# A change to a kernel

A Trainium2 kernel in raw Bass. Each change is traced through the code before it is run; then its result is given, and at the end why.

## The inputs

From the reference program:

~~~python
D_MODEL = 1024
BATCH = 1
SEQ = 512
DEPTH = 2
DEC_BATCH = 8
DEC_SEQ = 16
PAST_LEN = 256
CHUNK = 64
Q_BLOCK = 128
EPS = 1e-6
FOX_HEADS = 6
FOX_DIM = 64
FOX_W = FOX_HEADS * FOX_DIM
DSA_HEADS = 4
DSA_DIM = 64
DSA_W = DSA_HEADS * DSA_DIM
IDX_HEADS = 8
IDX_DIM = 32
TOPK_MAX = 256
MLA_HEADS = 6
MLA_Q_LORA = 256
MLA_KV_LORA = 128
MLA_NOPE = 64
MLA_ROPE = 32
MLA_V = 64
MLA_W = MLA_HEADS * MLA_V
ROPE_THETA = 10000.0
REL_BUCKETS = 32
REL_MAX_DIST = 128
D_FF = -(-8 * D_MODEL // (3 * 256)) * 256
IN_SPLITS = (FOX_W, FOX_W, FOX_W, FOX_HEADS,
             DSA_W, DSA_DIM, DSA_DIM, IDX_HEADS * IDX_DIM, IDX_DIM, IDX_HEADS,
             MLA_Q_LORA, MLA_KV_LORA, MLA_ROPE)
D_IN = sum(IN_SPLITS)
kernel_name = 'hybrid_streaming_encoder_step'
~~~

The reference program's inputs, by name, type and shape:

~~~text
x_prompt: float32 [1, 512, 1024]
x_sample: float32 [8, 16, 1024]
cache_fox_k: float32 [2, 8, 256, 6, 64]
cache_fox_v: float32 [2, 8, 256, 6, 64]
cache_fox_logf: float32 [2, 8, 256, 6]
cache_dsa_k: float32 [2, 8, 256, 64]
cache_dsa_v: float32 [2, 8, 256, 64]
cache_idx_k: float32 [2, 8, 256, 32]
cache_mla_ckv: float32 [2, 8, 256, 128]
cache_mla_kpe: float32 [2, 8, 256, 32]
rel_bias: float32 [32, 4]
norm_mix: float32 [2, 1024]
w_in: float32 [2, 1024, 2254]
fox_gq: float32 [2, 64]
fox_gk: float32 [2, 64]
fox_bf: float32 [2, 6]
dsa_gq: float32 [2, 64]
dsa_gk: float32 [2, 64]
idx_gk: float32 [2, 32]
mla_gqa: float32 [2, 256]
mla_wqb: float32 [2, 256, 576]
mla_gqn: float32 [2, 64]
mla_gqr: float32 [2, 32]
mla_gkv: float32 [2, 128]
mla_gkr: float32 [2, 32]
mla_wkvb: float32 [2, 128, 768]
mla_gkn: float32 [2, 64]
w_fox_out: float32 [2, 384, 1024]
w_dsa_out: float32 [2, 256, 1024]
w_mla_out: float32 [2, 384, 1024]
w_gate: float32 [2, 1024, 3072]
w_o: float32 [2, 1024, 1024]
norm_ffn: float32 [2, 1024]
w_ffn_in: float32 [2, 1024, 5632]
w_ffn_out: float32 [2, 2816, 1024]
~~~

## The kernel

This version passes the check below. Parts that the changes do not touch are left out, as marked.

~~~python
from contextlib import ExitStack
import concourse.bass as bass
from concourse import mybir
F32 = mybir.dt.float32
F32R = mybir.dt.float32r
BF16 = mybir.dt.bfloat16
ALU = mybir.AluOpType
ACT = mybir.ActivationFunctionType
AX = mybir.AxisListType
P = 128
D, DEPTH, SEQ, DECB, DECT, PAST = 1024, 2, 512, 8, 16, 256
FH, DH, MH, IH = 6, 4, 6, 8
HD, IDM, ROPE = 64, 32, 32
QL, KVL = 256, 128
DFF = 2816
TT = (SEQ + DECB * DECT) // P
# ... lines 17 to 68 left out
for _n, _w in (("ident", P), ("ones", P), ("tri", P), ("btri", P), ("suffix", P), ("fchunk", P), ("fdec", P), ("delta", DECT), ("bsel", DECB), ("cos", TT * ROPE),
# ... lines 70 to 75 left out
for _n, _w in (("eye", P), ("causal", P), ("chunk", P), ("mfox", 240), ("mall", 240), ("rsel", DECB * HD), ("gsel", FH * P), ("fsel", 4 * FH * DECT)):
# ... lines 77 to 81 left out
for _n, _w in (("gqa", QL), ("gkv", KVL), ("gkr", ROPE), ("gqr", ROPE), ("fgk", HD), ("dgk", HD),
               ("igk", IDM), ("fbf", FH)):
# ... lines 84 to 86 left out
FOX_ITEMS = [("fox", 2 * p + e, t) for p in range(FH // 2) for t in range(PT_TILES) for e in range(2)] + [("foxs", None, b) for b in range(DECB)]
MLA_ITEMS = [("mla", 2 * p + e, t) for p in range(MH // 2) for t in range(PT_TILES) for e in range(2)] + [("mlas", None, b) for b in range(DECB)]
DSA_ITEMS = [("dsa", h, t) for t in range(PT_TILES) for h in range(DH)] + [("dsas", None, b) for b in range(DECB)]
I_FOX, I_MLA, I_DSA = 0, len(FOX_ITEMS), len(FOX_ITEMS) + len(MLA_ITEMS)
ALL_ITEMS = FOX_ITEMS + MLA_ITEMS + DSA_ITEMS
N_ITEMS = len(ALL_ITEMS)
I_FOXS, I_MLAS, I_DSAS = I_MLA - DECB, I_DSA - DECB, N_ITEMS - DECB
# ... lines 94 to 96 left out
SIDE = [[] for _ in range(N_ITEMS + 6)]
for _b in range(DECB):
    SIDE[I_FOXS + 5 + _b].append(("foxs_out", _b))
# ... lines 100 to 103 left out
    SIDE[I_FOXS - 2 + _b].append(("foxs", _b))
    SIDE[I_DSAS - 2 + _b].append(("dsas_keys", _b))
for _t in range(TT):
    SIDE[I_FOXS + 2 + _t].append(("mla_turn", _t))
    SIDE[I_FOXS + 1 + _t].append(("mla_norm", _t))
    SIDE[I_FOXS + _t].append(("mla_expand", _t))
    SIDE[I_FOXS - 1 + _t].append(("mla_latent", _t))
# ... lines 111 to 117 left out
_ORDER = ("index_sum", "foxs_out", "mlas_out", "dsas_out", "mla_streams", "mla_turn", "mla_absorb", "mla_norm", "mlas_norm", "mla_expand", "mlas_keys", "mla_latent",
# ... lines 119 to 121 left out
_JOBS_OF = {"foxs_out": 1, "mlas_out": 1, "dsas_out": 1, "mla_streams": 1, "mla_turn": 4, "mla_absorb": 2, "mla_expand": 4, "mlas_keys": 2, "mla_latent": 1,
            "index": 1}
JOB, JOBS = {}, 0
DSA_ORDER = [TT - 1] + list(range(PT_TILES))
for _part, _jobs in ([(("dsa", _t), 2) for _t in DSA_ORDER] + [(("gate_sums", 0), 2), (("gate_past", 0), 1), (("weights", 0), 1)]
                     + [_part for _b in range(DECB) for _part in
                        [(("fox", _b - 2), 2)] * (0 <= _b - 2 < TT)]
                     + [(_p, 3 if _p == ("mla_expand", TT - 1) else _JOBS_OF[_p[0]]) for _side in SIDE for _p in _side if _p[0] in _JOBS_OF]):
    JOB[_part] = JOBS
# ... lines 131 to 136 left out
for _n, _item in enumerate(ALL_ITEMS):
    _sum += GATE_WEIGHT[_item[0]]
    while (len(GATE_AT) + 1 - GATE_FIRST) * _total <= (GATE_HALVES - GATE_FIRST) * _sum:
        GATE_AT.append(_n - _n % 2 if _n < I_FOXS else _n + 1 - _n % 2 if I_MLA <= _n < I_MLAS - 4
# ... lines 141 to 148 left out
HOME = {
# ... lines 150 to 152 left out
    "zd": 14848, "logf": 15232, "qzr": 15360, "at_dsa": 15360, "qf": 16256, "kn_mla": 16256, "qn_mla": 17792,
    "qrope": 19328, "ropet": 22400, "onehot": 22912, "gst": 23936, "bkrep": 26496, "at_fox": 26496, "ikrep": 29056,
    "masks_f32": 25472, "sq_a": 34176, "sq_b": 36480, "v_dsa": 38016, "kpe": 39296, "kt": 39936, "xt13": 39936,
    "gnorm": 40960, "g1": 40960, "ff_act": 45056, "act": 47616, "kf": 47616, "g3": 48640, "rope_new": 52224,
    "qzm": 52736, "wz": 53760, "ktb0": 53760, "rope_past1": 55040, "ctb1": 57088, "g6": 56320, "p_d": 57856, "mv": 60032, "g7": 64000,
    "qt": 66176, "relu": 66176, "g4": 71680, "p_i": 71904, "wkv": 78464, "g2": 79360, "wqb": 81536,
# ... lines 159 to 165 stand in the diff
for _part, _w in ([(("dsa", _t), 6) for _t in range(TT)] + [(("fox", _t), 12) for _t in range(TT)]
                  + [(("latent", _t), 3) for _t in range(TT)]
                  + [(_p, {"mla_expand": 18, "mlas_keys": 12}[_p[0]]) for _side in SIDE for _p in _side
                     if _p[0] in ("mla_expand", "mlas_keys")]):
    ROOT[_part] = len(ROOT_WIDTHS)
    ROOT_WIDTHS.append(_w)
RSLOT = 4
class Signal:
    def __init__(self, sem, per_layer=0, credit=0):
        self.sem, self.per_layer, self.credit = sem, per_layer, credit
    def at(self, layer, n):
        return layer * self.per_layer + (self.credit + n)
def build_program(nc, io):
    ctx = ExitStack()
    with ctx:
        def sig(name, per_layer=0, credit=0):
            return Signal(ctx.enter_context(nc.semaphore(name)), per_layer, credit)
# ... lines 183 to 201 left out
        def home(name, shape, dt=F32, of=None, off=0):
            at = r_pool + HOME[of or name] + off
            width = 2 if dt == BF16 else 4
            for n in shape[1:]:
                width *= n
            assert at + width <= nc.sbuf_usable_end, name
            return place(name, shape, at, dt)
# ... lines 209 to 218 left out
        wx_lo = [home("wx_lo0", [P, 1024], F32R, "sx", 4096), home("wx_lo1", [P, 1024], F32R, "sums")]
# ... lines 220 to 231 left out
        w8 = place("w8", [P, DECB], r_w8)
        top8 = place("top8", [P, 8], r_w8 + 32)
        x_sb = home("x_sb", [P, TT, D])
# ... lines 235 to 248 left out
        w_sums = home("w_sums", [P, SUMS, 512], F32, "sums")
# ... lines 250 to 258 left out
        p_v = home("p_v", [P, TT, 390])
# ... lines 260 to 264 left out
        wkv = home("wkv", [P, MH, 2 * HD])
        probs = home("probs", [P, 3, 512])
        probs_t = home("probs_t", [P, 4, 512])
# ... lines 268 to 272 left out
        qf, kf = (home(n, [P, FH // 2, SEQ]) for n in ("qf", "kf"))
# ... lines 274 to 276 left out
        logf = home("logf", [P, TT, FH])
        lf_t = home("lf_t", [P, 4, TT, FH], F32, "logf", 128)
        qn_fox, kn_fox = (home(n, [P, FH // 2, P]) for n in ("qn_fox", "kn_fox"))
        qz = home("qz", [P, 2, FH // 2, 96])
        ktb = [home(f"ktb{k}", [P, FH // 2, PAST], F32, f"ktb{k // 2}", 3072 * (k % 2)) for k in range(4)]
        lf_past = home("lf_past", [P, 2, 2, 120])
        cum_past = home("cum_past", [120, 2 * PAST])
# ... lines 284 to 290 stand in the diff
        qa = home("qa", [P, 2, MH, MD])
        ka = home("ka", [P, 2, MH, MD])
        qa_new = home("qa_new", [P, MH * MD], F32, "qa", 2304)
        ka_new = home("ka_new", [P, MH * HD], F32, "ka", 2304)
        qt, kt = (home(n, [MD, FH, SEQ]) for n in ("qt", "kt"))
        mv = home("mv", [P, PT_TILES, MH, HD])
        av = home("av", [P, 2, P])
        olt = home("olt", [P, MH, P])
        ckv_new = home("ckv_new", [P, KVL])
        qn_mla, kn_mla = (home(n, [P, FH // 2, P]) for n in ("qn_mla", "kn_mla"))
        qrope = home("qrope", [ROPE, MH, P])
        rope_new = home("rope_new", [ROPE, P])
        rope_past = [home(f"rope_past{k}", [ROPE, PAST], F32, f"rope_past{k // 2}", 1024 * (k % 2)) for k in range(4)]
        ckvc = home("ckvc", [P, DECB, 2, KVL])
        lat_scores = home("lat_scores", [P, 3, 2, MH * DECT])
        wkt, q_lat = home("wkt", [P, MH // 2, KVL]), home("q_lat", [P, MH, P])
        ctb = [home(f"ctb{k}", [P, PAST], F32, f"ctb{k // 2}", 1024 * (k % 2)) for k in range(4)]
        qzm = home("qzm", [P, 2, MH // 2, 96])
# ... lines 309 to 315 left out
        pen = home("pen", [P, 1152])
        sdec = home("sdec", [P, PAD + PAST + P])
        iktb = home("iktb", [P, 2, PAST])
        relus = home("relus", [P, 4, PAST + P])
        wz = home("wz", [P, DECB, P])
# ... lines 321 to 325 left out
        dv_past = home("dv_past", [P, DECB, 2, HD])
        ktbd = [home(f"ktbd{k}", [P, DECB // 2, PAST]) for k in range(2)]
# ... lines 328 to 336 left out
        def pen_of(t, a, b):
            return pen[:, PEN_AT[t] + a:PEN_AT[t] + b]
# ... lines 339 to 366 left out
        it_scores, it_max, it_exp, it_sum, it_tr, it_pt, it_pv, it_out = (
            sig(n, N_ITEMS) for n in ("it_scores", "it_max", "it_exp", "it_sum", "it_tr", "it_pt", "it_pv", "it_out"))
        it_norm = sig("it_norm", NORMED[-1])
        tp_done, tp_out = sig("tp_done", JOBS), sig("tp_out", JOBS)
        dsa_ready, fox_ready, latent_ready = (sig(n, TT) for n in ("dsa_ready", "fox_ready", "latent_ready"))
# ... lines 372 to 378 stand in the diff
        dv_in, ktbd_in = sig("dv_in", 16), [sig(f"ktbd_in{k}", 16) for k in range(2)]
        qz_ready, qzm_ready, zd_ready = (sig(n, DECB) for n in ("qz_ready", "qzm_ready", "zd_ready"))
        zi_ready, weights_ready, wz_ready = sig("zi_ready", 1), sig("weights_ready", 1), sig("wz_ready", 1)
        ix_done, ix_relu, ix_dec = (sig(n, DECB) for n in ("ix_done", "ix_relu", "ix_dec"))
        ix_used, sdec_made = sig("ix_used", len(IX_JOBS)), sig("sdec_made", 1)
        pen_ready, bias_in = sig("pen_ready", PT_TILES), sig("bias_in", 16 * 3 * DH)
        store_fox, store_mla, store_dsa = sig("store_fox", 3 * STORED), sig("store_mla", 2 * STORED), sig("store_dsa", 3 * STORED)
        dve_tick, pe_tick, pool_tick, sp_tick = (sig(n) for n in ("dve_tick", "pe_tick", "pool_tick", "sp_tick"))
# ... lines 387 to 428 left out
        block = ctx.enter_context(nc.Block())
        def own_wait(eng, tick):
            eng.sem_inc(tick.sem, 1)
        @block.sync
        def _(sp):
# ... lines 434 to 438 left out
            sp.dma_start(x_sb[:, 0, :], x_rows[0]).then_inc(x0_in[0].sem, 16)
            sp.dma_start(consts[:, 0:P], io["consts"][:, 0:P]).then_inc(ident_in.sem, 16)
            sp.dma_start(x_sb[:, 1, :], x_rows[1]).then_inc(x0_in[1].sem, 16)
            for L in range(DEPTH):
                def chunk(c, slot, width=1024, layer=L):
                    sp.wait_ge(lo_made.sem, lo_made.at(layer, c - 1))
                    own_wait(sp, sp_tick)
# ... lines 446 to 449 left out
                if L == 0:
                    chunk(0, 0, 2 * GROUPS[0][1])
                    chunk(1, 1, 2 * GROUPS[0][1])
                    sp.dma_start(x_sb[:, 2, :], x_rows[2]).then_inc(x0_in[2].sem, 16)
                    for t in range(3, TT):
                        sp.dma_start(x_sb[:, t, :], x_rows[t]).then_inc(x0_in[t].sem, 16)
                    sp.dma_start(consts[:, P:NCONST], io["consts"][:, P:NCONST]).then_inc(const_in.sem, 16)
                def past(name, b):
                    return io["cache_" + name][L, b].rearrange("(j p) n -> p j n", p=P)
                def all_past(name):
                    return io["cache_" + name][L].rearrange("b (j p) n -> p b j n", p=P)
                for c in range(4 if L else 2, C_GATE):
# ... lines 462 to 465 left out
                    if c == 8:
                        sp.wait_ge(w_used.sem, w_used.at(L, 2))
                        own_wait(sp, sp_tick)
                        sp.dma_start(lf_past[:, :, :, :], io["cache_fox_logf"][L]).then_inc(lf_in.sem, 16)
# ... lines 470 to 472 left out
                    if c == 4:
                        if L == 0:
                            sp.wait_ge(tab_early.sem, 1)
                            own_wait(sp, sp_tick)
                            sp.wait_ge(tab_late.sem, 1)
                            own_wait(sp, sp_tick)
                            sp.dma_start(io["bias_rows"].rearrange("h p n -> p h n"), bvec[:, :, :]).then_inc(tab_saved.sem, 16)
                            sp.wait_ge(masks_made.sem, 1)
                            own_wait(sp, sp_tick)
                        sp.wait_ge(y_out.sem, y_out.at(L, 0))
                        own_wait(sp, sp_tick)
                        sp.dma_start(iktb[:, :, :], io["cache_idx_kt"][L]).then_inc(iktb_in.sem, 16)
# ... lines 485 to 487 left out
                own_wait(sp, sp_tick)
# ... lines 489 to 493 left out
                own_wait(sp, sp_tick)
                sp.wait_ge(lf_log.sem, lf_log.at(L, 3))
                own_wait(sp, sp_tick)
                for t in range(TT):
                    k = p_qk[:, t, FH * HD:2 * FH * HD].rearrange("p (h d) -> p h d", d=HD)
                    sp.dma_start(out_rows("fox_k", L, t), k).then_inc(store_fox.sem, 16)
                    sp.dma_start(out_rows("fox_v", L, t), p_v[:, t, 0:FH * HD].rearrange("p (h d) -> p h d", d=HD)).then_inc(store_fox.sem, 16)
                    sp.dma_start(out_rows("fox_logf", L, t), logf[:, t, :]).then_inc(store_fox.sem, 16)
                def gate_store(k):
                    m, half = divmod(k, 2)
                    sp.wait_ge(g_moved.sem, g_moved.at(L, k + 1))
                    own_wait(sp, sp_tick)
# ... lines 506 to 512 left out
                sp.wait_ge(latent_ready.sem, latent_ready.at(L, TT))
                own_wait(sp, sp_tick)
                for t in range(TT):
                    sp.dma_start(out_rows("mla_ckv", L, t), p_m[:, t, QL:QL + KVL]).then_inc(store_mla.sem, 16)
                    sp.dma_start(out_rows("mla_kpe", L, t), kpe[:, t, :]).then_inc(store_mla.sem, 16)
                def fox_keys(b):
# ... lines 519 to 525 stand in the diff
                    sp.dma_start(rope_past[b % 4][:, :], io["cache_mla_kpet"][L, :, b, :]).then_inc(rope_in[b % 4].sem, 16)
                def bias_tables():
                    rows = io["bias_rows"]
                    for h in range(DH):
                        at = lambda off, ap: bass.AP(tensor=rows.tensor, offset=h * P * NTOK + off, ap=ap)
                        sp.dma_start(bias[:, h, :], at(P - 1, [[NTOK - 1, P], [1, 512]])).then_inc(bias_in.sem, 16)
                        r = slice(h * DECT, (h + 1) * DECT)
                        sp.dma_start(biasd[r, 0:PAST], at(PAST - 1, [[NTOK - 1, DECT], [1, PAST]])).then_inc(bias_in.sem, 16)
                        sp.dma_start(biasd[r, PAST:PAST + P].rearrange("p (b t) -> p b t", t=DECT),
                                     at(SEQ - 1, [[NTOK - 1, DECT], [0, DECB], [1, DECT]])).then_inc(bias_in.sem, 16)
                def gates_back(n):
                    sp.dma_start(graw[n][:, :, :], io["gates"][n]).then_inc(g_in.sem, 16)
                for step in range(N_ITEMS + 2):
# ... lines 539 to 541 left out
                    if step == 6:
                        sp.wait_ge(store_dsa.sem, store_dsa.at(L, STORED * 3))
                        own_wait(sp, sp_tick)
                        sp.wait_ge(store_fox.sem, store_fox.at(L, STORED * 3))
                        own_wait(sp, sp_tick)
                        sp.wait_ge(store_mla.sem, store_mla.at(L, STORED * 2))
                        own_wait(sp, sp_tick)
                        sp.wait_ge(it_scores.sem, it_scores.at(L, 6))
                        own_wait(sp, sp_tick)
                        for b in range(4):
                            fox_keys(b)
# ... lines 553 to 568 stand in the diff
                        sp.wait_ge(it_max.sem, it_max.at(L, 39))
                        own_wait(sp, sp_tick)
                        for b in range(4):
                            latents(b)
                            rope_keys(b)
                        sp.dma_start(wkt[:, :, :], io["mla_wkvbt"][L]).then_inc(wkt_in.sem, 16)
                        sp.dma_start(ckvc[:, :, :, :], all_past("mla_ckv")).then_inc(ckvc_in.sem, 16)
                    b = step - (I_MLAS - 5)
                    if 4 <= b < DECB:
                        sp.wait_ge(tp_done.sem, tp_done.at(L, JOB["mlas_keys", b - 4] + 2))
                        own_wait(sp, sp_tick)
                        latents(b)
                    b = step - (I_MLAS - 2)
                    if 4 <= b < DECB:
                        sp.wait_ge(it_scores.sem, it_scores.at(L, I_MLAS + b - 3))
                        own_wait(sp, sp_tick)
                        rope_keys(b)
                    if step == 47:
                        sp.wait_ge(it_max.sem, it_max.at(L, 46))
                        own_wait(sp, sp_tick)
                        bias_tables()
                    if step == 71:
                        sp.wait_ge(it_max.sem, it_max.at(L, 70))
                        own_wait(sp, sp_tick)
                        sp.wait_ge(it_out.sem, it_out.at(L, 64))
                        own_wait(sp, sp_tick)
                        sp.dma_start(ktbd[0][:, :, :], io["cache_dsa_kt"][L, :, 0:4, :]).then_inc(ktbd_in[0].sem, 16)
                        sp.dma_start(dv_past[:, :, :, :], all_past("dsa_v")).then_inc(dv_in.sem, 16)
                    if step == 73:
                        sp.wait_ge(tp_out.sem, tp_out.at(L, JOB["mla_streams", 0] + 1))
                        own_wait(sp, sp_tick)
                        sp.dma_start(ktbd[1][:, :, :], io["cache_dsa_kt"][L, :, 4:8, :]).then_inc(ktbd_in[1].sem, 16)
                    if step == 73:
                        for half in range(2):
                            sp.wait_ge(g_out[half].sem, g_out[half].at(L, 16 * 3 * GATE_KEPT))
                            own_wait(sp, sp_tick)
                    if step in (73, 75, 77, 78, 79, 80):
                        sp.wait_ge(it_max.sem, it_max.at(L, step - 1))
                        own_wait(sp, sp_tick)
# ... lines 608 to 614 left out
                for n in range(KD - 2):
                    chunk(C_OUTS + 4 + n, n % 2)
                    if n == 1:
                        sp.wait_ge(y_used.sem, y_used.at(L, 9))
                        own_wait(sp, sp_tick)
                        if L:
                            sp.wait_ge(y_out.sem, y_out.at(L, 0))
                            own_wait(sp, sp_tick)
                    if n >= 1:
                        sp.dma_start(x_sb[:, n - 1, :], (y_rows if L else x_rows)[n - 1]).then_inc(x_in.sem, 16)
                sp.wait_ge(mix_ready.sem, mix_ready.at(L, KD))
                own_wait(sp, sp_tick)
# ... lines 627 to 629 left out
                def ff_chunk(c):
                    before = c - 4 if c >= C_FF + 6 else c - 2
                    if c < C_FF + 4 or c >= C_FF + 6:
                        sp.wait_ge(lo_made.sem, lo_made.at(L, MADE[before]))
                        own_wait(sp, sp_tick)
                    else:
                        sp.wait_ge(ln_tr.sem, ln_tr.at(L, 4 * TT))
                        own_wait(sp, sp_tick)
                    if before - before % 2 in FAST:
                        sp.wait_ge(sums_made.sem, sums_made.at(L, SUMS * (FAST.index(before - before % 2) + 1)))
                        own_wait(sp, sp_tick)
# ... lines 641 to 644 left out
                own_wait(sp, sp_tick)
# ... lines 646 to 650 left out
                for t in range(TT):
                    if L == DEPTH - 1 and t == TT - 1:
                        sp.wait_ge(x_added.sem, x_added.at(L, 7 * TT))
                        own_wait(sp, sp_tick)
                        sp.dma_start(y_rows[t][:, 0:512], x_sb[:, t, 0:512]).then_inc(y_out.sem, 16)
                    first = 512 if L == DEPTH - 1 and t == TT - 1 else 0
                    sp.wait_ge(x_added.sem, x_added.at(L, 7 * TT + t + 1))
                    own_wait(sp, sp_tick)
                    sp.dma_start(y_rows[t][:, first:D], x_sb[:, t, first:D]).then_inc(y_out.sem, 16)
            sp.wait_ge(y_out.sem, 16 * (TT * DEPTH + 1))
            sp.wait_ge(gnorm_in.sem, 16 * (2 * DEPTH + 1))
        @block.tensor
        def _(pe):
# ... lines 664 to 683 left out
            for L in range(DEPTH):
# ... lines 685 to 735 left out
                def column_tile(pair, c, w0, nk, x_pair):
                    for kk in range(nk):
                        for n, (w, x) in enumerate(w_of(c)):
                            for half in range(2):
                                mm = pe.matmul(ps[:, 2 * pair + half, 0:HALF],
# ... lines 741 to 744 left out
                def unread_products(n):
                    for _ in range(n):
# ... lines 747 to 778 left out
                def transposes(j, blocks):
# ... lines 780 to 784 left out
                    last.then_inc(tp_done.sem, 1)
                def block(a, n):
                    return bass.AP(tensor=a.tensor, offset=a.offset + n * P, ap=[list(a.ap[0]), [1, P]])
# ... lines 788 to 809 left out
                def scores(i):
# ... lines 811 to 815 left out
                    bank, past, new = i % 3, slice(0, PAST), slice(PAST, width)
# ... lines 817 to 820 left out
                    if i == I_MLA:
                        moved(JOB["mla_turn", TT - 1] + 4)
# ... lines 823 to 825 left out
                    elif kind in ("foxs", "mlas"):
# ... lines 827 to 837 left out
                        if kind == "mlas":
                            pe.matmul(ps[0:rows, bank, past], qzr[:, s, :], rope_past[t % 4][:, :], start=True, stop=False)
                            for m in range(2):
                                pe.matmul(ps[0:rows, bank, m * P:(m + 1) * P], lat_scores[:, t % 3, m, :], ident, start=False, stop=False)
                        q, spans = (qz, ((past, ktb[t % 4]), (new, kn_fox))) if kind == "foxs" else (qzm, ((new, kn_mla),))
                        for cols, keys in spans:
                            for pair in range(FH // 2):
                                r = slice(32 * pair, 32 * pair + 32)
                                pe.matmul(ps[r, bank, cols], q[:, s, pair, r], keys[:, pair, :], start=cols is past, stop=False)
                        if kind == "foxs":
                            pe.matmul(ps[0:rows, bank, past], msk("fsel", 96 * (t % 4), 96 * (t % 4) + 96, 120), gate_past[t // 4][:, :],
# ... lines 849 to 855 left out
                    else:
# ... lines 857 to 861 left out
                        pe.matmul(ps[0:rows, bank, past], zd[:, s, :], ktbd[t // 4][:, t % 4, :], start=True, stop=False)
# ... lines 863 to 865 left out
                def turn(i):
                    _, _, _, rows, blocks, _ = item_shape(i)
# ... lines 868 to 879 left out
                def pair_values(i):
                    kind, h, t, rows, blocks, _ = item_shape(i)
# ... lines 882 to 887 left out
                    for j in range(blocks):
                        for e in range(2):
                            v = {"fox": lambda: p_v[:, j, HD * (h - 1 + e):HD * (h + e)], "mla": lambda: mv[:, j, h - 1 + e, :],
                                 "dsa": lambda: v_dsa[:, j, :]}[kind]()
                            mm = pe.matmul(ps[HD * e:HD * e + HD, bank, 0:P], v, probs_t[:, (i - 1 + e) % 4, j * P:(j + 1) * P],
                                           start=j == 0, stop=j == blocks - 1)
                    mm.then_inc(it_pv.sem, 2)
                def values(i):
                    kind, h, t, rows, blocks, _ = item_shape(i)
# ... lines 897 to 900 left out
                    s, pt = t % 2, probs_t[:, i % 4, :]
                    if i == I_MLAS:
                        pe.wait_ge(cn_made.sem, cn_made.at(L, 1))
                        pe.wait_ge(ckvc_in.sem, ckvc_in.at(L, 16))
                    if i == I_DSAS:
                        pe.wait_ge(dv_in.sem, dv_in.at(L, 16))
                    pe.wait_ge(it_pt.sem, it_pt.at(L, i + 1))
                    pe.wait_ge(it_out.sem, it_out.at(L, i))
                    order = (2, 0, 1) if kind == "foxs" else range(blocks)
# ... lines 910 to 919 stand in the diff
                            c = ckvc[:, t, j, :] if j < 2 else ckv_new[:, :]
                            mm = pe.matmul(ps[0:96, 4, 0:KVL], pt[:, j * P:j * P + 96], c, start=first, stop=last)
                        if kind == "dsas":
                            v = dv_past[:, t, j, :] if j < 2 else v_dsa[:, TT - 1, :]
                            mm = pe.matmul(ps[0:rows, 4, 0:HD], pt[:, j * P:j * P + rows], v, start=first, stop=last)
                    mm.then_inc(it_pv.sem, 1)
                def beside(kind, n):
                    if (kind, n) not in JOB:
                        return
                    j, s = JOB[kind, n], n % 2
                    if kind == "index":
# ... lines 931 to 933 left out
                        pe.matmul(ps[:, bank, 0:(t + 1) * P], xt13[r, h // 4, t * P:(t + 1) * P],
                                  xt13[r, 2, 0:(t + 1) * P], start=True, stop=True).then_inc(tp_done.sem, 1)
                    if kind == "mla_latent":
                        pe.wait_ge(latent_ready.sem, latent_ready.at(L, n + 1))
                        transposes(j, [p_m[:, n, k * P:(k + 1) * P] for k in range(3)])
                    if kind == "mla_expand":
                        moved(JOB["mla_latent", n] + 1)
                        for half in range(2):
# ... lines 942 to 945 left out
                            mm.then_inc(tp_done.sem, 1)
                        for half in range(2 if n < PT_TILES else 1):
                            bank = bank_of(j + 2 + half)
                            pe.matmul(ps[:, bank, 0:384].rearrange("p (h d) -> p h d", h=MH), ct[:, s, 2, :],
                                      wkv[:, :, HD * half:HD * half + HD], start=True, stop=True).then_inc(tp_done.sem, 1)
                    if kind == "mla_turn":
# ... lines 952 to 956 left out
                        else:
                            transposes(j, [block(qa_new[:, :], pair) for pair in range(3)])
                            rope_cols = [qa_new[:, 384 + ROPE * h:384 + ROPE * h + ROPE] for h in range(MH)]
                            transposes(j + 1, rope_cols[0:4])
                            transposes(j + 2, rope_cols[4:6])
                            transposes(j + 3, [block(ka_new[:, :], pair) for pair in range(3)] + [kpe[:, TT - 1, :]])
                    if kind in ("foxs_out", "mlas_out", "dsas_out"):
                        i, rows = {"foxs_out": (I_FOXS, 96), "mlas_out": (I_MLAS, 96), "dsas_out": (I_DSAS, DH * DECT)}[kind]
                        pe.wait_ge(it_out.sem, it_out.at(L, i + n + 1))
                        transposes(j, [av[0:rows, s, :]])
                    if kind == "mla_streams":
                        moved(JOB["mlas_out", DECB - 1] + 1)
                        bank = bank_of(j)
                        for h in range(MH):
                            e, pair = h % 2, h // 2
                            mm = pe.matmul(ps[HD * e:HD * e + HD, bank, pair * P:(pair + 1) * P], wkv[:, h, HD:2 * HD], olt[:, h, :],
                                           start=True, stop=True)
                        mm.then_inc(tp_done.sem, 1)
                    if kind == "mlas_keys":
                        pe.wait_ge(ctb_in[n % 4].sem, ctb_in[n % 4].at(L, 16 * (n // 4 + 1)))
                        for m in range(2):
                            bank = bank_of(j + m)
                            pe.matmul(ps[:, bank, 0:384].rearrange("p (h d) -> p h d", h=MH), ctb[n % 4][:, m * P:(m + 1) * P],
                                      wkv[:, :, 0:HD], start=True, stop=True)
                            if n + m == 0:
                                moved(JOB["mla_absorb", 0] + 2)
                            pe.matmul(ps[:, bank, 384:384 + MH * DECT].rearrange("p (h t) -> p h t", h=MH), ctb[n % 4][:, m * P:(m + 1) * P],
                                      q_lat[:, :, DECT * n:DECT * n + DECT], start=True, stop=True).then_inc(tp_done.sem, 1)
                    if kind == "mla_absorb":
                        moved(JOB["mla_turn", TT - 1] + 4)
                        pe.wait_ge(wkt_in.sem, wkt_in.at(L, 16))
                        banks = [bank_of(j + e) for e in range(2)]
                        for pair in range(MH // 2):
                            for e in range(2):
                                r = slice(HD * e, HD * e + HD)
                                mm = pe.matmul(ps[:, banks[e], pair * P:(pair + 1) * P], wkt[r, pair, :], qn_mla[r, pair, :], start=True, stop=True)
                                if pair == MH // 2 - 1:
                                    mm.then_inc(tp_done.sem, 1)
# ... lines 995 to 997 left out
                for t in DSA_ORDER:
                    j = JOB["dsa", t]
                    transposes(j, [p_d[:, t, n * P:(n + 1) * P] for n in range(2)])
                    transposes(j + 1, [block(bkrep[:, t, :, :], 0), p_i[:, t, 0:P], p_i[:, t, P:2 * P], block(ikrep[:, t, :, :], 0)])
# ... lines 1002 to 1004 left out
                bank = bank_of(JOB["gate_sums", 0])
# ... lines 1006 to 1010 left out
                mm.then_inc(tp_done.sem, 1)
                bank = bank_of(JOB["gate_sums", 0] + 1)
                pe.matmul(ps[0:102, bank, 0:P], lfr[:, TT - 1, :], cst("btri"), start=True, stop=True).then_inc(tp_done.sem, 1)
                bank = bank_of(JOB["gate_past", 0])
                pe.wait_ge(lf_in.sem, lf_in.at(L, 16))
                for half in range(2):
                    at = PAST * half
                    pe.matmul(ps[0:120, bank, at:at + P], lf_past[:, half, 0, :], cst("suffix"), start=True, stop=False)
                    pe.matmul(ps[0:120, bank, at:at + P], lf_past[:, half, 1, :], cst("ones"), start=False, stop=True)
                    mm = pe.matmul(ps[0:120, bank, at + P:at + PAST], lf_past[:, half, 1, :], cst("suffix"), start=True, stop=True)
                mm.then_inc(tp_done.sem, 1)
                bank = bank_of(JOB["weights", 0])
                pe.wait_ge(weights_ready.sem, weights_ready.at(L, 1))
                pe.matmul(ps[:, bank, 0:DECB], block(expd[:, :, :], 0), cst("bsel"), start=True, stop=True).then_inc(tp_done.sem, 1)
                gate_half(1)
                def fox_transposes(t):
                    pe.wait_ge(fox_ready.sem, fox_ready.at(L, t + 1))
                    j = JOB["fox", t]
                    transposes(j, [p_qk[:, t, n * P:(n + 1) * P] for n in range(3)])
                    transposes(j + 1, [p_qk[:, t, n * P:(n + 1) * P] for n in range(3, 6)])
                def index_scores(i):
# ... lines 1032 to 1037 left out
                    for j in range(4):
                        r = slice(IDM * j, IDM * j + IDM)
                        pe.matmul(ps[:, j, 0:PAST], zi[r, i, :], iktb[r, i, :], start=True, stop=False)
# ... lines 1041 to 1044 left out
                def index_sums(i):
# ... lines 1046 to 1048 left out
                    for j in range(4):
                        r = slice(32 * j, 32 * j + 32)
                        mm = pe.matmul(ps[r, 4, 0:PAST + P], wz[:, 2 * j + i, r], relus[:, j, :], start=i == 0, stop=i == 1)
# ... lines 1052 to 1065 left out
                moved(JOB["fox", TT - 1] + 2)
# ... lines 1067 to 1191 left out
        @block.scalar
        def _(act):
# ... lines 1194 to 1198 left out
            for L in range(DEPTH):
# ... lines 1200 to 1204 left out
                def norm_hi(q):
                    def mean_square(t):
# ... lines 1207 to 1212 left out
                        act.activation(x_squares[:, :], x_sb[:, t, :], ACT.Square, scale=D ** -0.5,
# ... lines 1214 to 1245 left out
                proj = [lambda t: p_d[:, t, :], lambda t: p_i[:, t, :], lambda t: p_qk[:, t, 0:384],
                        lambda t: p_qk[:, t, 384:768], lambda t: p_v[:, t, :], lambda t: p_m[:, t, :]]
                for g, (_, width) in enumerate(GROUPS):
# ... lines 1249 to 1266 left out
                def move(j, make):
                    act.wait_ge(tp_done.sem, tp_done.at(L, j + 1))
# ... lines 1269 to 1297 left out
                def turned_out(i):
                    _, _, _, rows, blocks, _ = item_shape(i)
                    act.wait_ge(it_tr.sem, it_tr.at(L, i + 1))
                    if i >= 4:
                        act.wait_ge(it_pv.sem, it_pv.at(L, i - 3))
                    view = lambda a: a.rearrange("p (j r) -> p j r", r=P)[:, :, 0:rows]
                    copy(view(probs_t[:, i % 4, 0:blocks * P]), view(ps[:, 3, 0:blocks * P])).then_inc(it_pt.sem, 1)
                def normalise(i):
                    _, _, _, rows, blocks, width = item_shape(i)
# ... lines 1307 to 1311 left out
                def outputs(i):
                    kind, h, t, rows, _, _ = item_shape(i)
                    if pair_done(i) == 0:
                        return
                    act.wait_ge(it_pv.sem, it_pv.at(L, i + 1))
# ... lines 1317 to 1327 left out
                def beside(kind, n):
                    if (kind, n) not in JOB:
                        return
                    j, s = JOB[kind, n], n % 2
                    if kind == "index":
                        w = (IX_JOBS[n][0] + 1) * P
                        if n < 2:
                            act.wait_ge(ix_dec.sem, ix_dec.at(L, DECB))
# ... lines 1336 to 1338 left out
                    if kind == "mla_latent":
                        move(j, lambda b: copy(ct[:, s, :, :], as_blocks(b, 3)))
                    if kind == "mla_expand":
# ... lines 1342 to 1349 left out
                        def k_parts(b):
                            copy(ka[:, s, :, 0:HD], b[:, 0:384].rearrange("p (h c) -> p h c", h=MH))
# ... lines 1352 to 1368 left out
                    if kind == "mlas_keys":
                        act.wait_ge(sq_sum.sem, sq_sum.at(L, ROOT[kind, n]))
                        for m in range(2):
                            def k_parts(b):
                                copy(lat_scores[:, n % 3, m, :], b[:, 384:384 + MH * DECT])
# ... lines 1374 to 1384 left out
                    if kind == "mlas_out":
                        move(j, lambda b: copy(olt[:, :, DECT * n:DECT * n + DECT], b[:, 0:96].rearrange("p (h t) -> p h t", h=MH)))
# ... lines 1387 to 1389 left out
                for t in DSA_ORDER:
                    rows = slice(t * P, (t + 1) * P)
                    move(JOB["dsa", t], lambda b: copy(qtd[:, :, rows], as_blocks(b, 2), gcol[:, 1:2]))
# ... lines 1393 to 1395 left out
                    move(JOB["dsa", t] + 1, xt_parts)
# ... lines 1397 to 1400 left out
                move(JOB["gate_sums", 0], gate_rows)
# ... lines 1402 to 1404 left out
                move(JOB["gate_sums", 0] + 1, new_rows)
                def past_rows(b):
                    copy(cum_past[:, :], b[0:120, :])
# ... lines 1408 to 1410 left out
                move(JOB["gate_past", 0], past_rows)
                move(JOB["weights", 0], lambda b: copy(w8[:, :], b[:, 0:DECB]))
                def fox_moves(t):
                    j = JOB["fox", t]
# ... lines 1415 to 1417 left out
                    else:
                        move(j, lambda b: copy(qn_fox[:, :, :], as_blocks(b, 3), gcol[:, 0:1]))
                        move(j + 1, lambda b: copy(kn_fox[:, :, :], as_blocks(b, 3)))
                def index_relus(i):
# ... lines 1422 to 1424 left out
                    for j in range(4):
                        act.activation(relus[:, j, :], ps[:, j, 0:PAST + P], ACT.Relu).then_inc(ix_relu.sem, 1)
# ... lines 1427 to 1461 left out
                two = lambda pair: ps[:, 2 * pair:2 * pair + 2, 0:HALF]
# ... lines 1463 to 1549 left out
        @block.gpsimd
        def _(pool):
# ... lines 1552 to 1556 left out
            for L in range(DEPTH):
# ... lines 1558 to 1573 left out
                for n, width in enumerate(ROOT_WIDTHS):
# ... lines 1575 to 1578 left out
                    if n == 3 * TT:
                        pool.wait_ge(latent_ready.sem, latent_ready.at(L, TT))
                        pool.tensor_copy(ckv_new[:, :], p_m[:, TT - 1, QL:QL + KVL]).then_inc(cn_made.sem, 1)
# ... lines 1582 to 1627 left out
        @block.vector
        def _(dve):
# ... lines 1630 to 1638 left out
            for L in range(DEPTH):
# ... lines 1640 to 1646 left out
                def norm(q, added):
# ... lines 1648 to 1654 left out
                    def scaled(t):
# ... lines 1656 to 1658 left out
                        dve.scalar_tensor_tensor(xn[:, t % 2, :], x_sb[:, t, :], lnr[:, t:t + 1], gnorm[:, :], ALU.mult, ALU.mult).then_inc(ln_xn.sem, 1)
# ... lines 1660 to 1687 left out
                def row_added(L, og, index, c, bank0, t):
# ... lines 1689 to 1692 left out
                    x = x_sb[:, t, bass.ds(og * 512, 512)]
# ... lines 1694 to 1743 left out
                def fox_sums(t):
# ... lines 1745 to 1749 left out
                    step(sums_of(("fox", t), FH, sq_b[:, :], HD))
                    roots_of(("fox", t), [(0, 12, 1.0 / HD)])
                def fox_norm(t):
                    rooted(("fox", t))
                    qk = p_qk[:, t, :].rearrange("p (h d) -> p h d", d=HD)
                    step(mul(qk, qk, cols_bcast(root_of(("fox", t), 0, 2 * FH), HD)))
                    k = p_qk[:, t, 384:768].rearrange("p (h d) -> p h d", d=HD)
                    step(mul(k, k, rows_bcast(gn("fgk"), FH))).then_inc(fox_ready.sem, 1)
# ... lines 1758 to 1777 left out
                for c in range(1, C_GATE + 1):
                    if c > 1:
                        lo(c, c % 2, 2 * GROUPS[c // 4][1] if c < C_GATE else 1024)
                    for first, sums, norm_rows in ((9, dsa_sums, dsa_norm), (17, fox_sums, fox_norm)):
                        if first < c <= first + TT:
                            norm_rows(c - first - 1)
                        if first <= c < first + TT:
                            sums(c - first)
                    if c == 8:
                        dve.wait_ge(wq_in.sem, wq_in.at(L, 16 * 2))
                    if c == 23:
                        dve.wait_ge(proj_out.sem, proj_out.at(L, 5 * TT))
                        step(dve.tensor_tensor(z, p_v[:, :, FH * HD:FH * HD + FH], rows_bcast(gn("fbf"), TT), ALU.add))
# ... lines 1791 to 1795 left out
                for at in (0, 64, 96):
                    last = dve.tensor_copy(lfr[:, :, at:at + FH], logf[:, :, :])
                last.then_inc(lfr_made.sem, 1)
                dve.wait_ge(tp_out.sem, tp_out.at(L, JOB["dsa", TT - 1] + 2))
# ... lines 1800 to 1812 left out
                dve.wait_ge(tp_out.sem, tp_out.at(L, JOB["weights", 0] + 1))
                for m in range(DECB):
# ... lines 1815 to 1819 left out
                pieces = [(cum_past[:, PAST * k:PAST * k + PAST], gate_past[k][:, :], 120) for k in range(2)] + [(cum_new[:, :], gate_new[:, :], 102)]
# ... lines 1821 to 1834 left out
                dve.wait_ge(ix_dec.sem, ix_dec.at(L, DECB))
# ... lines 1836 to 1866 left out
                def beside(kind, n):
                    s = n % 2
                    if kind == "index_sum":
# ... lines 1870 to 1872 left out
                        dve.wait_ge(tp_out.sem, tp_out.at(L, JOB["index", n] + 1))
# ... lines 1874 to 1889 left out
                    if kind == "foxs":
                        if n == 0:
                            dve.wait_ge(fills_made.sem, fills_made.at(L, 3))
                        own_queries(qz[:, s, 0, :], qn_fox[:, :, :], n).then_inc(qz_ready.sem, 1)
                    if kind == "mla_expand":
                        dve.wait_ge(tp_out.sem, tp_out.at(L, JOB[kind, n] + 3))
# ... lines 1896 to 1901 left out
                    if kind == "mla_norm":
# ... lines 1903 to 1906 left out
                        step(mul(q_pe, q_pe, rows_bcast(gn("gqr"), MH)))
                        if n < PT_TILES:
                            mul(q, q, cols_bcast(root_of(part, 0, 6), HD))
                            mul(k, k, cols_bcast(root_of(part, 12, 18), HD))
                            dve.tensor_copy(ka[:, s, :, HD:MD], rows_bcast(kpe[:, n, :], MH))
                            rope(q_pe, q_pe, MH, n).then_inc(heads_ready.sem, 1)
                        else:
                            dve.wait_ge(tp_done.sem, tp_done.at(L, JOB["mla_turn", n - 1] + 4))
                            mul(qa_new[:, 0:384].rearrange("p (h d) -> p h d", d=HD), q, cols_bcast(root_of(part, 0, 6), HD))
                            mul(ka_new[:, :].rearrange("p (h d) -> p h d", d=HD), k, cols_bcast(root_of(part, 12, 18), HD))
                            rope(qa_new[:, 384:576].rearrange("p (h d) -> p h d", d=ROPE), q_pe, MH, n).then_inc(heads_ready.sem, 1)
                        dve.drain()
                    if kind == "mlas_keys":
                        dve.wait_ge(tp_out.sem, tp_out.at(L, JOB[kind, n] + 2))
# ... lines 1921 to 1924 left out
                    if kind == "mlas_norm":
# ... lines 1926 to 1932 left out
                        dst = qzr[:, s, :].rearrange("p (h t) -> p h t", h=MH)
# ... lines 1934 to 1938 left out
                def at_split(k0, nk, a):
                    dve.wait_ge(w_used.sem, w_used.at(L, C_OUTS))
                    dve.wait_ge(tp_out.sem, tp_out.at(L, JOB["mla_streams", 0] + 1))
# ... lines 1942 to 1968 left out
                two = lambda pair: ps[:, 2 * pair:2 * pair + 2, 0:HALF]
# ... lines 1970 to 2111 left out
def shape_constants():
# ... lines 2113 to 2118 left out
    pos = np.concatenate([np.arange(SEQ), PAST + np.tile(np.arange(DECT), DECB)]).reshape(TT, P)
# ... lines 2120 to 2124 left out
    rsel = (np.arange(P)[:, None, None, None] == DECT * np.arange(DECB)[None, :, None, None] + np.arange(DECT)) & np.ones((1, 1, DH, 1), bool)
    tables = {
# ... lines 2127 to 2131 left out
        "gsel": np.repeat((np.arange(P)[:, None] % 32 == np.arange(FH)) & (np.arange(P) // 32 != 1)[:, None], P, 1),
# ... lines 2133 to 2191 left out
        for at in (0, 64, 96):
# ... lines 2193 to 2220 left out
~~~

## The check

Each version is built for the chip and then run in the instruction-level simulator with its race detector on. The run must end, and the outputs must be finite and agree with the reference within bounds. A version can fail by a data race, a semaphore race, a deadlock, NaN or inf, wrong values, a read of memory that it has not written, or a refusal by the build. The simulator fills memory that was never written with NaN and refuses most reads of bytes that still belong to an earlier tile.

## Change 1, to the kernel above

~~~diff
--- before.py
+++ after.py
@@ -159,7 +159,7 @@
     "gate_new": 86144, "cum_new": 86400, "xt0": 87040, "sx": 88576, "qtd": 89600, "probs": 94720, "sg": 100864, "mixacc": 100864,
     "p_qk": 100864, "bias": 100864, "qa": 100864, "ct": 105472, "xn": 105984, "rx": 105984, "ktb1": 108544,
     "at_mla": 109056, "x_squares": 114176, "ub": 114176, "gate_past1": 116224, "g5": 116736,
-    "vc": 116736, "ckvc": 116736, "sums": 118272, "lf_past": 118272, "cum_past": 120192, "qn_fox": 122880, "probs_t": 124928, "iktb": 124928, "relus": 126976, "x_sb": 126464, "gate_past0": 124416, "pen": 133120,
+    "vc": 116736, "vc2_0": 57856, "vc2_1": 114688, "ckvc": 116736, "sums": 118272, "lf_past": 118272, "cum_past": 120192, "qn_fox": 122880, "probs_t": 124928, "iktb": 124928, "relus": 126976, "x_sb": 126464, "gate_past0": 124416, "pen": 133120,
     "av": 137728, "ckv_new": 138752, "g0": 139264, "p_v": 139264, "q_lat": 139264, "kn_fox": 147072,
 }
 ROOT, ROOT_WIDTHS = {}, []
@@ -284,7 +284,7 @@
         gate_past = [home(f"gate_past{k}", [120, PAST], BF16) for k in range(2)]
         cum_new = home("cum_new", [102, P])
         gate_new = home("gate_new", [102, P], BF16)
-        vc = [home(f"vc{k}", [P, 2, FH * HD], F32, "vc", 3072 * k) for k in range(2)]
+        vc = [[home(f"vc{k}_{j}", [P, MH * HD], F32, f"vc2_{j}" if k == 2 else "vc", 0 if k == 2 else 3072 * k + 1536 * j) for j in range(2)] for k in range(3)]
         kpe = home("kpe", [P, TT, ROPE])
         ropet = home("ropet", [P, 2, MH, ROPE])
         ct = home("ct", [P, 2, 3, P])
@@ -372,7 +372,7 @@
         heads_ready, lat_ready, wkt_in = sig("heads_ready", TT), sig("lat_ready", DECB), sig("wkt_in", 16)
         lf_abs, lf_log = sig("lf_abs", 1), sig("lf_log", 3)
         lfr_made, grow_made = sig("lfr_made", 1), sig("grow_made", 1)
-        vc_in = [[sig(f"vc_in{k}_{j}", 16 * DECB // 2) for j in range(2)] for k in range(2)]
+        vc_in = [[sig(f"vc_in{k}_{j}", 16 * len(range(k, DECB, 3))) for j in range(2)] for k in range(3)]
         ktb_in, ctb_in, rope_in = ([sig(f"{n}{k}", 16 * DECB // 4) for k in range(4)] for n in ("ktb_in", "ctb_in", "rope_in"))
         ckvc_in, cn_made = sig("ckvc_in", 16), sig("cn_made", 1)
         iktb_in, lf_in, gate_past_made = sig("iktb_in", 16), sig("lf_in", 16), sig("gate_past_made", 1)
@@ -519,7 +519,7 @@
                     sp.dma_start(ktb[b % 4][:, :, :], io["cache_fox_kt"][L, b].rearrange("(r p) n -> p r n", p=P)).then_inc(ktb_in[b % 4].sem, 16)
                 def fox_values(b):
                     for j in range(2):
-                        sp.dma_start(vc[b % 2][:, j, :], past("fox_v", b)[:, j, :]).then_inc(vc_in[b % 2][j].sem, 16)
+                        sp.dma_start(vc[b % 3][j][:, :], past("fox_v", b)[:, j, :]).then_inc(vc_in[b % 3][j].sem, 16)
                 def latents(b):
                     sp.dma_start(ctb[b % 4][:, :], io["cache_mla_ckvt"][L, b]).then_inc(ctb_in[b % 4].sem, 16)
                 def rope_keys(b):
@@ -553,16 +553,16 @@
                     if step == 12:
                         sp.wait_ge(it_max.sem, it_max.at(L, 12))
                         own_wait(sp, sp_tick)
-                        for b in range(2):
+                        for b in range(3):
                             fox_values(b)
                     b = step - (I_FOXS - 2)
                     if 4 <= b < DECB:
                         sp.wait_ge(it_scores.sem, it_scores.at(L, I_FOXS + b - 3))
                         own_wait(sp, sp_tick)
                         fox_keys(b)
-                    b = step - (I_FOXS + 2)
-                    if 2 <= b < DECB:
-                        sp.wait_ge(it_pv.sem, it_pv.at(L, I_FOXS + b - 1))
+                    b = step - (I_FOXS + 1)
+                    if 3 <= b < DECB:
+                        sp.wait_ge(it_pv.sem, it_pv.at(L, I_FOXS + b - 2))
                         own_wait(sp, sp_tick)
                         fox_values(b)
                     if step == 40:
@@ -910,10 +910,10 @@
                     for j in order:
                         first, last = j == order[0], j == order[-1]
                         if kind == "foxs" and j < 2:
-                            pe.wait_ge(vc_in[s][j].sem, vc_in[s][j].at(L, 16 * (t // 2 + 1)))
+                            pe.wait_ge(vc_in[t % 3][j].sem, vc_in[t % 3][j].at(L, 16 * (t // 3 + 1)))
                         if kind == "foxs":
                             for pair in range(FH // 2):
-                                v = block(vc[s][:, j, :] if j < 2 else p_v[:, TT - 1, :], pair)
+                                v = block(vc[t % 3][j][:, :] if j < 2 else p_v[:, TT - 1, :], pair)
                                 r = slice(32 * pair, 32 * pair + 32)
                                 mm = pe.matmul(ps[r, 4, 0:P], pt[:, j * P + 32 * pair:j * P + 32 * pair + 32], v, start=first, stop=last)
                         if kind == "mlas":
~~~

### Trace

1. The diff, hunk by hunk.
 - `HOME`: adds `"vc2_0": 57856` and `"vc2_1": 114688`.
 - `vc`: was two tiles `[P, 2, 384]`. It is now three pairs of `[P, 384]` tiles, with pair 2 at the two new homes.
 - `vc_in`: was 2x2 semaphores with 64 per layer. It is now 3x2, with a per-layer total counted by `range(k, DECB, 3)`.
 - `fox_values`: indexes by `b % 3` instead of `b % 2`.
 - Sync step 12: three loads instead of two. The later refill uses `I_FOXS + 1`, starts at `b = 3` and waits `it_pv` at `I_FOXS + b - 2`.
 - PE `values`: waits and reads by `t % 3` and `t // 3 + 1`.

2. Constants. `SEQ` 512 gives 4 prompt tiles (mv of 4*6*64*4 = 6144 B at 60032 ends at 66176, where `qt` starts). `FOX_ITEMS` then has 3*4*2 = 24 entries plus 8 stream items, so `I_FOXS` = 24 and `I_MLA` = 32. TT is 5.

3. Semaphore totals. Does each `vc_in` count match its loads? For k=0, b = 0, 3, 6 gives 48. For k=1, b = 1, 4, 7 gives 48. For k=2, b = 2, 5 gives 32. Each half has its own semaphore. PE waits 16 at t = 0, 1, 2, then 32 at t = 3, 4, 5, then 48 at t = 6, 7. In layer 1 the base is 48 or 32, equal to what layer 0 delivered. Can two loads in flight fill one count? Load b+3 is issued only after `it_pv` shows that b was consumed, and PE waited for the full count of b before that. This closes on `pe.wait_ge(vc_in[t % 3][j].sem, ...)`.

4. Refill timing. At step 28, b = 3 waits `it_pv` for 24 + 1 = 25 items, so item 24 (t=0) has finished reading pair 0. At step 30, b = 5 waits for 27, so item 26 (t=2) is done. At step 32, b = 7 waits for 29, so t=4 is done with pair 1. Could the earlier issue deadlock? The old code at step 28 had b = 2 waiting for the same value 25, so the SP queue waits for nothing later at that step. The new refill asks for no value that depends on its own load, because t = b needs the load and the wait names t = b - 3. No cycle shows.

5. Bytes of pairs 0 and 1. Offset 3072*k + 1536*j from 116736 gives 116736, 118272, 119808 and 121344, ending at 122880. This is exactly the old region with the old half layout. `qn_fox` begins at 122880. Nothing changes here.

6. Bytes of `vc2_1`: 114688 to 116224. The neighbour `ktb[3]` is at 108544 + 3072 = 111616 and ends at 114688, so it only touches. `gate_past1` begins at 116224, so it also only touches. `p_qk` is 5*768*4 = 15360 B from 100864, ending at 116224, so it covers these bytes. Is it still alive at step 12? Step 6 waits `store_fox` for all its stores. The PE transposes of `p_qk` come before the items, where `moved(JOB["fox", TT - 1] + 2)` stands. `at_mla` starts at 109056; its shape and its writing lines are left out, so nothing is charged to it. This tile raises no fault in the printed lines.

7. Bytes of `vc2_0`: 57856 + 384*4 = 1536, so 57856 to 59392. `p_d` starts at 57856. Its stores are covered by `store_dsa` at step 6, and its PE transposes run in the `DSA_ORDER` loop before the items. `mv` starts at 60032, above the tile.

8. What else lies between 53760 and 60032? `ktb = [home(f"ktb{k}", [P, FH // 2, PAST], F32, f"ktb{k // 2}", 3072 * (k % 2)) ...]`. Each tile is 3*256*4 = 3072 B. `ktb[0]` is 53760 to 56832, and `ktb[1]` is 56832 to 59904. So `vc2_0` lies entirely inside `ktb[1]`, from byte 1024 to byte 2560 of each partition row: all of pair 1's keys and the first half of pair 2's. Both tiles span 128 partitions. Are the two uses separated in time?

9. Writers at the first trip. At step 6 SP runs `for b in range(4): fox_keys(b)`, so b = 1 writes `ktb[1]` and increments `ktb_in[1]`. At step 12 SP waits `it_max` at 12 and then runs `fox_values` for b = 0, 1, 2. The b = 2, j = 0 DMA writes `vc[2][0]`, the bytes 57856 to 59392. Does anything make SP wait for the `ktb[1]` DMA before this? The printed waits between them are on `it_max`, which counts fox prompt items 0 to 11, and those use `qf` and `kf`, not `ktb`. No printed line makes SP wait on `ktb_in[1]`. The Trainium skill states on its DMA page that two DMAs on the same queue are not ordered in their writes, and that the completion semaphore is the ordering available. So their shared queue alone does not order the two writes to the same bytes.

10. The reader. The foxs item t = 1 is item 25. Its `scores` does `pe.matmul(ps[r, bank, cols], q[:, s, pair, r], keys[:, pair, :], ...)` with `ktb[1]`, reading all three pairs. This comes after step 12's issue, because SP does not wait for item 25's scores before loading `vc2_0`. Nothing in the printed code orders the `vc2_0` write after that read. PE waits on `vc_in[2][0]` first in `values` for t = 2, which is later. So whichever order occurs, key columns are normally replaced by values.

11. A later trip. `fox_keys(5)` is issued at step 27 (b = step - 22), waiting `it_scores` at 24 + 2 = 26, so item 25's scores are done. It rewrites `ktb[1]`, including 57856 to 59392. The values of t = 2 (item 26) read `vc[2][0]` in that span, and `it_scores` 26 does not imply that `it_pv` has reached 27. This is a further collision. Then `fox_values(5)` at step 30 writes over `ktb[1]` again, near the scores of t = 5 (item 29).

12. The later tenants `ctb1` (57088 to 59136) load at step 40 behind `it_max` at 39. They meet `vc2_0` only after its last use at t = 5, item 29, so they add no more certain fault than the one above.

13. Operands. `block(vc[t % 3][j][:, :], pair)` takes 128 elements at offset pair*128 of a 384-wide row, ending at 384. Base, dtype and partitions match the old operand. The DMA shapes are `[128, 384]` on both sides. Nothing here gives the build cause to refuse, and the assert in `home` tests only the upper end of memory.

14. Weighing. The rotation by three, its semaphore counts and its refill waits are sound. The new home of `vc2_0` is not: it lies inside `ktb[1]`, which is live from step 6 through item 29. The first collision is the step 12 load against the step 6 key load, with no wait on `ktb_in[1]` between them, on every schedule of layer 0. Wrong attention scores would follow, but the race detector meets the unordered accesses earlier. The forecast is a data race on SBUF.

Verdict before the run: it fails with a data race (chance of passing: 4 in 100).

### Result

The version read memory that it had not written, or went out of bounds.

~~~text
RuntimeError: Attempt to read data for sbuf tensor ktb1_148 (id: 105) accessed memory that's potentially conflicting with
  - vc2_0_161 (line 189, 
~~~

## Trying a fix

Steps 8 to 10 found this fault. The message names `ktb1` and `vc2_0`: bytes 57856 to 59392 lie inside the keys at 56832 to 59904. A repair has to supply 1536 bytes unused until item 29's values, and a first load ordered behind their last tenant.

~~~diff
--- before.py
+++ after.py
@@ -160,5 +160,5 @@
     "p_qk": 100864, "bias": 100864, "qa": 100864, "ct": 105472, "xn": 105984, "rx": 105984, "ktb1": 108544,
     "at_mla": 109056, "x_squares": 114176, "ub": 114176, "gate_past1": 116224, "g5": 116736,
-    "vc": 116736, "vc2_0": 57856, "vc2_1": 114688, "ckvc": 116736, "sums": 118272, "lf_past": 118272, "cum_past": 120192, "qn_fox": 122880, "probs_t": 124928, "iktb": 124928, "relus": 126976, "x_sb": 126464, "gate_past0": 124416, "pen": 133120,
+    "vc": 116736, "vc2_0": 142336, "vc2_1": 114688, "ckvc": 116736, "sums": 118272, "lf_past": 118272, "cum_past": 120192, "qn_fox": 122880, "probs_t": 124928, "iktb": 124928, "relus": 126976, "x_sb": 126464, "gate_past0": 124416, "pen": 133120,
     "av": 137728, "ckv_new": 138752, "g0": 139264, "p_v": 139264, "q_lat": 139264, "kn_fox": 147072,
 }
@@ -554,5 +554,5 @@
                         sp.wait_ge(it_max.sem, it_max.at(L, 12))
                         own_wait(sp, sp_tick)
-                        for b in range(3):
+                        for b in range(2):
                             fox_values(b)
                     b = step - (I_FOXS - 2)
@@ -562,5 +562,5 @@
                         fox_keys(b)
                     b = step - (I_FOXS + 1)
-                    if 3 <= b < DECB:
+                    if 2 <= b < DECB:
                         sp.wait_ge(it_pv.sem, it_pv.at(L, I_FOXS + b - 2))
                         own_wait(sp, sp_tick)
~~~

The new tile, 142336 to 143872, starts where `q_lat` ends and stays below `p_v` tile 4 at 145504. It covers dead bytes of `p_v` once item 23's values are done, and the load of b = 2 at step 27 waits `it_pv` at 24 for exactly that. The vc_in counts stay 48 and 32, and three pairs still rotate. The wait needs only earlier PE work, so a deadlock is unlikely. A tenant in a left-out line is the remaining risk. Chance of passing: 86 in 100.

The patched version passed the check.

The pass bears out the new address together with the later first load; neither was tested alone, and the patched version was not run on a chip. It cures the fault and keeps the three pairs. It gives up the load of b = 2 at step 12. Half 1 of that load waits for `it_pv` 24 too, although its tile at 114688 did not move, so by the printed lines that half could likely stay at step 12.

## Why change 1 failed

The rule that decides the case stands under "The check": the simulator refuses most reads of bytes that still belong to an earlier tile. Here it guards the key read in item 25's `scores`; by the message, `vc2_0` conflicted with the keys when that tile was read. Before the change both value pairs lay from 116736 on, clear of all four key tiles.

A chip would be harmed (not run): with two live tenants on the bytes and no printed wait between them, b = 1's keys or b = 2's values can be destroyed.

The trace in hindsight. Steps 8 to 10 reached the cause with correct bytes. Step 14 chose the wrong report: "the race detector meets the unordered accesses earlier" was assumed. Step 10 put item 25's read after step 12's load, and in this run the read did come after it and was refused. Its reason, "because SP does not wait for item 25's scores", does not prove that order.

Step 10's "whichever order occurs, key columns are normally replaced by values" is also false. If the read comes first it still gets the keys, and if the key DMA lands last, the keys survive and the values are spoilt.

Step 6 compared `vc2_1` with its neighbours but passed over `x_squares` and `ub`, both at 114176; the tile stays there in the patched version, which passes. The collisions of step 11 are absent from it, because no value tile lies on the keys any more.

To carry over. When a new buffer gets a hand-picked address, expand every tile computed from a shared home (`3072 * (k % 2)` here) and compare byte spans and lifetimes. If a live tile under another name is overwritten before its read, and no race is reported first, forecast the simulator's ownership refusal.
